# A change to a kernel

A Trainium2 kernel in raw Bass. Each change is traced through the code before it is run; then its result is given, and at the end why.

## The inputs

From the reference program:

~~~python
D_MODEL = 1024
BATCH = 1
SEQ = 256
DEPTH = 2
N_A = DEPTH // 2
N_B = DEPTH - N_A
LRU_WIDTH = D_MODEL
LRU_HEADS = 8
LRU_BLOCK = LRU_WIDTH // LRU_HEADS
LRU_CONV = 4
LRU_C = 8.0
N_HEADS = 8
HEAD_DIM = D_MODEL // N_HEADS
Q_BLOCK = 128
D_FF = 3 * D_MODEL
FFN_CONV = 3
DN_ALPHA = (2 * DEPTH) ** 0.25
DN_BETA = (8 * DEPTH) ** -0.25
LN_EPS = 1e-5
GRID_W = 64
CTX_LEN = 256
A_GROUPS = 4
A_GROUP_DIM = 128
A_WIDTH = A_GROUPS * A_GROUP_DIM
B_WIDTH = 512
CONV_WIDTH = 31
CONV_PAD = (CONV_WIDTH - 1) // 2
AB_IN = A_WIDTH + 2 * B_WIDTH
AB_MIX = A_WIDTH + B_WIDTH
C_HEADS = 4
C_KV_HEADS = 2
C_GROUP = C_HEADS // C_KV_HEADS
C_HEAD_DIM = 128
C_WIDTH = C_HEADS * C_HEAD_DIM
C_KV_WIDTH = C_KV_HEADS * C_HEAD_DIM
D_HEADS = 4
D_NOPE = 128
D_ROPE = 64
D_V = 128
Q_LORA = 384
KV_LORA = 256
D_WIDTH = D_HEADS * D_V
CD_IN = C_WIDTH + 2 * C_KV_WIDTH + Q_LORA + KV_LORA + D_ROPE
CD_MIX = C_WIDTH + D_WIDTH
ROPE_THETA = 10000.0
N_GROUPS = 4
EXPERTS_PER_GROUP = 8
TOP_K = 2
def setup_inputs(seed=0):
    out = dict(first_inputs(seed))
    for name, value in second_inputs(seed + 1).items():
        if name != "x":
            out[name + "_2"] = value
    return out
def setup_inputs(seed=0):
    import zlib
    import numpy as np
    out = dict(_drawn_inputs(seed))
    spreads = {}
    factors = {'lru_b_in': 3.617,
     'lru_conv_b': 4.266,
     'lru_b_gates': 8.0,
     'lru_b_out': 6.014,
     'ffn_conv_b': 6.565,
     'ctx_2': 3.014,
     'norm_mix_g_2': 3.889,
     'conv_b_2': 7.22,
     'conv_norm_g_2': 5.1,
     'q_norm_g_2': 8.0,
     'k_norm_g_2': 8.0,
     'cq_norm_g_2': 8.0,
     'ckv_norm_g_2': 8.0,
     'router_grp_b_2': 8.0,
     'router_exp_b_2': 5.64}
    for name, (base, spread) in spreads.items():
        noise = np.random.default_rng([zlib.crc32(name.encode()), seed]).standard_normal(out[name].shape)
        drawn = base * np.exp(spread * noise) if base else spread * noise
        out[name] = __import__('jax').numpy.asarray(drawn.astype(out[name].dtype))
    for name, factor in factors.items():
        out[name] = (out[name] * factor).astype(out[name].dtype)
    return out
~~~

## The kernel

This version passes the check below. Parts that the changes do not touch are left out, as marked.

~~~python
from contextlib import ExitStack
import numpy as np
import concourse.bass as bass
from concourse import mybir
ALU = mybir.AluOpType
ACT = mybir.ActivationFunctionType
AX = mybir.AxisListType
F32 = mybir.dt.float32
BF16 = mybir.dt.bfloat16
I32 = mybir.dt.int32
ds = bass.ds
P = 128
D = 1024
KT = D // P
S = 256
N2 = 2 * S
NH = 8
FF = 3 * D
CH = 512
NJ = FF // CH
MJ = CH // P
SLOTS = 6
MSLOTS = 6
PAIRS = 7
ALPHA = (2 * 2) ** 0.25
LN_EPS = 1e-5
RMS_EPS = 1e-6
NE = 32
B = 64
NTOK = [2 * S, S]
NBLK = [2 * (((2 * n + NE * B) // B + 1) // 2) for n in NTOK]
CONV = 31
PADC = CONV // 2
GRID_W = 64
LN_MEAN, LN_STD, LN_VAR = 0, 2, 3
VEC = {}
# ... lines 37 to 46 left out
NVEC = _at
TAB = {}
# ... lines 49 to 56 left out
NTAB = _at
def tables():
# ... lines 59 to 70 left out
    both = lambda a: a.reshape(2, P, S).transpose(1, 0, 2).reshape(P, 2 * S)
# ... lines 72 to 84 left out
    put("iota", np.tile(p, (P, 1)).astype(np.float64))
    put("thresh", np.tile(np.arange(8) * B, (P, 1)).astype(np.float64))
# ... lines 87 to 89 left out
    def __init__(self, eng, sem):
        self.eng, self.sem, self.n, self.turn, self.per, self.start = eng, sem, 0, None, 0, 0
    def mark(self, ins):
        self.n += 1
        ins.then_inc(self.sem, 1)
        return self.n
    def wait(self, n):
        if self.turn is None:
            self.eng.wait_ge(self.sem, n)
        else:
            self.eng.wait_ge(self.sem, self.turn * self.per + n)
    def __call__(self, ins):
        self.wait(self.mark(ins))
    def loop(self, turn, per):
        self.turn, self.per, self.start = turn, per, self.n
    def end_loop(self, turns=None):
        assert self.n - self.start == self.per, (self.n - self.start, self.per)
        self.turn = None
        if turns is not None:
            self.n = self.start + self.per * turns
def build(nc, a):
    ctx = ExitStack()
    with ctx:
        def sb(name, shape, dt=F32):
            return ctx.enter_context(nc.sbuf_tensor(name, shape, dt))
        def sem(name):
            return ctx.enter_context(nc.semaphore(name))
        def sems(name, n):
            return [sem(f"{name}{i}") for i in range(n)]
        ring = sb("ring", [P, MSLOTS + 2, KT * CH])
        X = sb("X", [P, KT, N2])
# ... lines 121 to 137 left out
        T = ctx.enter_context(nc.psum_tensor("T", [P, 8, 512], F32))
        def tabv(name, n, off=0, rows=P):
            return tab[0:rows, TAB[name] + off:TAB[name] + off + n]
        def vc(name, i=0, n=1):
            return vec[:, VEC[name] + i:VEC[name] + i + n]
        ident, ones = tabv("ident", P), tabv("ones", P)
        def flat(t):
            return t[:, :, :].rearrange("p a n -> p (a n)")
        def part(t, off, *dims):
            n = int(np.prod(dims))
            v = flat(t)[:, off:off + n]
            if len(dims) == 2:
                return v.rearrange("p (a b) -> p a b", a=dims[0])
            if len(dims) == 3:
                return v.rearrange("p (a b c) -> p a b c", a=dims[0], b=dims[1])
            return v
        x1 = X[:, :, 0:S]
        NO_ROW = max(NBLK) * B
        y_rows = nc.dram_tensor("y_rows", (NO_ROW + P, D), F32, kind="Internal").ap()
        def cols(w, n0, n):
            return w[:, n0:n0 + n].rearrange("(k p) n -> p k n", p=P)
        chunks, c0 = [], {}
        slot_of, nth, prev, _users = [], [], [], {}
        def add(name, sources, slots):
            c0[name] = len(chunks)
            for src, s_ in zip(sources, slots, strict=True):
                c = len(chunks)
                chunks.append(src)
                slot_of.append(s_)
                users = _users.setdefault(s_, [])
                prev.append(users[-1] if users else None)
                users.append(c)
                nth.append(len(users))
        def ffn_slots(a0, a1):
            return [x for j in range(NJ) for x in ((a0, a1)[j % 2], (a0, a1)[j % 2] + 1, 4, 4, 5)]
# ... lines 173 to 187 left out
        def slot(c, k=KT, n=CH):
            return ring[:, slot_of[c], 0:k * n].rearrange("p (k n) -> p k n", k=k)
        def mslot(s, k=KT, n=CH):
            return ring[:, s, 0:k * n].rearrange("p (k n) -> p k n", k=k)
        w_landed = sems("w_landed", SLOTS)
# ... lines 193 to 203 left out
        def bank(u, n=2 * S):
            return T[:, u % 4, 0:n]
        def pair(u):
            return T[:, u % 4, :].rearrange("p (a n) -> p a n", a=2)
        def take(pe, u):
            if u >= 4:
                pe.wait_ge(free[u % 4], u // 4)
        def got(eng, u):
            eng.wait_ge(full[u % 4], u // 4 + 1)
        def read(eng, u):
            eng.wait_ge(free[u % 4], u // 4 + 1)
# ... lines 215 to 228 left out
        def pipelined(n, base):
            order = [("a", 0), ("a", 1)]
            for i in range(n):
                order.append(("b", i))
                if i >= 1:
                    order.append(("c", i - 1))
                if i + 2 < n:
                    order.append(("a", i + 2))
            order.append(("c", n - 1))
            return order, {key: base + j for j, key in enumerate(order)}
# ... lines 239 to 257 left out
        r = {k: sem(k) for k in (
            "ge", "gx", "m_ready", "dest", "planned", "zeroed", "m_full", "sg", "hm", "hT_full", "hT", "xT", "tr",
            "y_full", "m_act", "oh", "oh_own", "y_to", "y_all", "cb", "gw", "gw_full", "gw_out", "y_last")}
        for k, n in (("landed", MSLOTS), ("a_even", 4), ("a_odd", 4), ("y_out", 2), ("y_sc", 2), ("y_st", 4), ("cg", 4)):
            r[k] = sems(k, n)
        cd_sq, cd_qk, cd_n, cd_rot = sem("cd_sq"), sem("cd_qk"), sem("cd_n"), sem("cd_rot")
        so_m, so_n = sem("so_m"), sem("so_n")
        block = ctx.enter_context(nc.Block())
        N_CONST, N_LATE = 1, 5
        att_order, att_u = pipelined(NH, u0["att"])
        so_order, so_u = pipelined(16, u0["soft"])
        def first_turn(eng, l):
            return 1 + eng.value_load(plan[0:1, 0, 0:1], min_val=NE // 2 - 1, max_val=NBLK[0] // 2 - 1) if l else 0
        def final_turn(eng, l, t0):
            return t0 + eng.value_load(plan[0:1, l, 0:1], min_val=NE // 2 - 1, max_val=NBLK[l] // 2 - 1)
        def turn_of_layer(i, t0, l):
            return i if l == 0 else nc.s_assert_within(i - t0, 0, NBLK[l] // 2 - 1, skip_runtime_bounds_check_because=
                                                       "the loop runs from t0 over at most that many turns")
# ... lines 276 to 284 left out
        U = part(S2, 0, 4, 2, S + 2 * PADC)
        fa = part(H, 0, 4, 4, 256)
        hrow = part(S2, 0, 4, D)
        yb = part(S1, 3072, 2, 512)
        xgT, sg, hm, hT = part(S1, 0, 8, P), part(S1, 1024, 2, 256), part(S1, 1536, 2, 256), part(S1, 2048, 2, 256)
        onehot = part(S1, 2560, 4, P)
        gwT, y_last = part(S1, 0, 512), part(S1, 3072, D)
        g0, g1 = part(H, 0, 4, D), part(S3, 0, 4, D)
        qk, vC, cq = part(S1, 0, 4, 512), part(S1, 2048, 4, 256), part(S1, 3072, 3, S)
# ... lines 294 to 298 left out
        def kt8(t, k, n=S):
            return t[:, k, 0:n]
        TT = [NTOK[l] // P for l in range(2)]
        nsq0 = [0, 4, 6, 10, 14, 18]
        ACT_F = ACT.Identity
        @block.sync
        def _(sp_):
# ... lines 306 to 319 left out
            def static(c):
                if prev[c] is not None:
                    released(prev[c])
                src = chunks[c]
                k, n = src.shape[1], src.shape[2]
                sp_.dma_start(slot(c, k, n), src).then_inc(w_landed[slot_of[c]], 16)
            def ffn(l):
# ... lines 327 to 331 left out
                def load(i, p, j, peeled=False):
                    src = (up[:, :, ds(i * (2 * CH) + p * CH, CH)], up[:, :, ds(i * (2 * CH) + (p * CH + FF), CH)],
                           mw[:, :, ds(i * (4 * CH) + 2 * p * CH, CH)], mw[:, :, ds(i * (4 * CH) + (2 * p + 1) * CH, CH)],
                           down[:, ds(i * (2 * MJ) + p * MJ, MJ), :])[j]
                    c = base + 5 * p + j
                    if peeled:
                        released(prev[c])
                    else:
                        released(prev[c + 10], i - 1)
                    sp_.dma_start(slot(c, src.shape[1], src.shape[2]), src).then_inc(w_landed[slot_of[c]], 16)
                def pair_of_turns(i, peeled=False):
                    load(i, 0, 0, peeled)
                    if not peeled:
                        load(i - 1, 1, 3)
                    for p, j in ((0, 1), (0, 2), (0, 4), (1, 0), (0, 3), (1, 1), (1, 2), (1, 4)):
                        load(i, p, j, peeled)
# ... lines 348 to 351 left out
            def moe(l):
                weights = (a["exp_w_gate"], a["exp_w_up"], a["exp_w_down"])
                def load(m, w, at=None, sem_=None):
                    if m % 3 == 2:
                        src, dst_ = w.rearrange("e (c p a) n -> p (e c) (a n)", c=2, p=P), mslot(m, 2, 2 * D)
                    else:
                        src, dst_ = w.rearrange("e (p k) n -> p (e k n)", p=P), ring[:, m if at is None else at, :]
                    sp_.dma_start(dst_, src).then_inc(r["landed"][m] if sem_ is None else sem_, 16)
                even, odd = r["a_even"][2 * l:2 * l + 2], r["a_odd"][2 * l:2 * l + 2]
                for m in (3, 4, 5, 2, 0, 1):
                    released(max(c for c in _users[m] if c < before_moe[l]))
                    load(m, weights[m % 3][l][m // 3:m // 3 + 1], sem_=even[m] if m < 2 else None)
                t0 = first_turn(sp_, l)
                for j, u in ((1, (u0["out_ab"] + 7, so_u["c", 15])[l]), (0, u0[f"rows{l}"] + 2 * TT[l] - 1)):
                    sp_.wait_ge(full[u % 4], u // 4 + 1)
                    load(j, weights[j][l][2:3], MSLOTS + j, odd[j])
                sp_.wait_ge(r["planned"], l + 1)
                tl = final_turn(sp_, l, t0)
                def expert_of(i, s):
                    at = turn_of_layer(i, t0, l)
                    return sp_.value_load(plan[0:1, l, ds(at * 2 + (1 + s), 1)], min_val=0, max_val=NE - 1)
                def gate_up(i, e):
                    sp_.wait_ge(r["m_full"], 2 * i + 2)
                    for j in range(2):
                        load(3 + j, weights[j][l][ds(e, 1)])
                def gate_up_first(i, e, at, sems_):
                    for j in range(2):
                        load(j, weights[j][l][ds(e, 1)], at + j, sems_[j])
                def turn(i, at, sems_):
                    gate_up_first(i + 1, expert_of(i + 1, 0), at, sems_)
                    a0, b0 = expert_of(i, 0), expert_of(i, 1)
                    gate_up(i, b0)
                    down(i, 0, a0)
                    down(i, 1, b0)
                def late_turn(i):
                    a0, b0 = expert_of(i, 0), expert_of(i, 1)
                    gate_up(i, b0)
                    down(i, 0, a0)
                    e = expert_of(i + 1, 0)
                    sp_.wait_ge(r["m_full"], 2 * i + 3)
                    gate_up_first(i + 1, e, 0, even)
                    down(i, 1, b0)
                def down(i, s, e):
                    sp_.wait_ge(r["y_full"], 2 * i + (s + 1))
                    load(3 * s + 2, weights[2][l][ds(e, 1)])
                sp_.wait_ge(r["m_full"], 2 * t0 + 3)
                turn(t0 + 1, 0, even)
                with sp_.Fori(1, PAIRS) as q:
                    turn(t0 + 2 * q, MSLOTS, odd)
                    turn(t0 + 2 * q + 1, 0, even)
                with sp_.Fori(t0 + 2 * PAIRS, tl) as i:
                    late_turn(i)
                a0, b0 = expert_of(tl, 0), expert_of(tl, 1)
                gate_up(tl, b0)
                down(tl, 0, a0)
                down(tl, 1, b0)
                if l == 0:
                    sp_.wait_ge(r["y_full"], tl * 2 + 4)
            half = CH // 2
            sp_.dma_start(slot(0)[:, :, 0:half], chunks[0][:, :, 0:half]).then_inc(s_first, 16)
# ... lines 412 to 424 left out
        def _(pe):
            def landed(c):
                pe.wait_ge(w_landed[slot_of[c]], 16 * nth[c])
            def dense(c, n_tiles, rhs, u, width, k_tiles=KT, n=CH, m0=0, ready=None):
                w = slot(c, k_tiles, n)
                per = 512 // width
                for m in range(n_tiles):
                    if m % per == 0:
                        take(pe, u + m // per)
                    for k in range(k_tiles):
                        if m == 0 and ready is not None:
                            pe.wait_ge(ready[0], ready[1] + k + 1)
                        ins = pe.matmul(bank(u + m // per)[:, (m % per) * width:(m % per + 1) * width],
# ... lines 438 to 441 left out
            def quarter_sums(x, n, start, stop, bank_=7):
                for q in range(4):
                    ins = pe.matmul(T[32 * q:32 * q + 32, bank_, 0:n // 4], ones[:, 0:32], x[:, q * n // 4:(q + 1) * n // 4],
                                    start=start, stop=stop)
                return ins
            def spread(n, bank_=6):
                for q in range(4):
                    ins = pe.matmul(T[:, bank_, q * n // 4:(q + 1) * n // 4], ident[:, 32 * q:32 * q + 1].to_broadcast([P, P]),
                                    std[:, 1, 0:n // 4], start=True, stop=True)
                return ins
            def keep_busy(n, bank_=5):
                for _ in range(n):
                    pe.matmul(T[:, bank_, :], zb[:, 0:P], zb[:, :], start=True, stop=True)
            def layer_norm(i):
# ... lines 456 to 461 left out
                ins.then_inc(ln_mean, 1)
                keep_busy(5)
                for k in range(KT):
                    if k % 2 == 0:
# ... lines 466 to 474 left out
                else:
                    keep_busy(6)
                pe.wait_ge(ln_rs, i + 1)
                spread(S, LN_STD).then_inc(ln_bc, 1)
                keep_busy(4, 1)
            def ffn(l):
                base = c0[f"ffn{l}"]
                with pe.Fori(0, NJ // 2) as i:
                    for p in range(2):
                        ca, cb, cd = (base + 5 * p + j for j in (0, 1, 4))
                        wa, wb, wd = slot(ca), slot(cb), slot(cd, MJ, D)
                        def up(m):
                            pe.wait_ge(f_conv, i * 8 + (4 * p + 24 * l + m + 1))
                            for h, w in ((0, wa), (1, wb)):
                                for k in range(KT):
                                    if p == 0 and m == 0 and h == 0:
                                        pe.wait_ge(x_ready, 16 * l + k + 1)
                                    ins = pe.matmul(T[:, m % 2, h * S:(h + 1) * S], w[:, k, m * P:(m + 1) * P],
                                                    x1[:, k, :], start=(k == 0), stop=(k == KT - 1))
                            ins.then_inc(f_full, 1)
                        def down(m):
                            pe.wait_ge(g_ready, i * 8 + (4 * p + 24 * l + m + 3))
                            for d in range(KT):
                                ins = pe.matmul(T[:, 4 + d // 2, (d % 2) * S:(d % 2 + 1) * S], wd[:, m, d * P:(d + 1) * P],
                                                gT[:, m % 2, :], start=False, stop=False, skip_group_check=True)
                            ins.then_inc(g_used, 1)
# ... lines 501 to 520 left out
                        ins.then_inc(mod_turned, 1)
            def norm_sums(r, k_tiles=KT, n=N2, sq=S1, off=0):
                for k in range(k_tiles):
                    if k % 2 == 0:
                        pe.wait_ge(n_sq, nsq0[r] + k // 2 + 1)
                    ins = quarter_sums(sq[:, off + k, 0:n], n, k == 0, k == k_tiles - 1)
                ins.then_inc(n_ms, 1)
            def norm_spread(r, n=N2):
                pe.wait_ge(n_rs, r + 1)
                spread(n).then_inc(n_bc, 1)
            def norm(r, k_tiles=KT, n=N2, sq=S1, off=0):
                norm_sums(r, k_tiles, n, sq, off)
                keep_busy(6)
                norm_spread(r, n)
                keep_busy(6)
            def route(l):
                tt = TT[l]
                u = u0[f"logit{l}"]
                take(pe, u)
# ... lines 540 to 548 left out
                for t in range(tt):
                    for hf in range(2):
# ... lines 551 to 555 left out
                        ins.then_inc(full[u % 4], 1)
                keep_busy(8)
                pe.wait_ge(r["m_ready"], l + 1)
                m_ = rt[:, 0:tt * NE].rearrange("p (t e) -> p t e", t=tt)
# ... lines 560 to 572 left out
            def experts(l):
                t0 = first_turn(pe, l)
                if l == 0:
                    pe.sem_inc(r["m_full"], 2)
                    pe.sem_inc(r["y_full"], 2)
                def turn_tokens(i):
                    pe.wait_ge(r["xT"], 2 * i + 1)
                    pe.wait_ge(r["oh"], i + 1)
                    for k in range(KT):
                        for t in range(TT[l]):
                            ins = pe.matmul(T[:, 6 + k // 4, (k % 4) * P:(k % 4 + 1) * P],
                                            hrow[:, t, k * P:(k + 1) * P], onehot[:, t, :],
                                            start=(t == 0), stop=(t == TT[l] - 1))
                    ins.then_inc(r["tr"], 1)
                def up(i, s, at, sems_, nth_):
                    for j in range(2):
                        pe.wait_ge(sems_[j], 16 * nth_)
                    pe.wait_ge(r["xT"], 2 * i + (s + 2))
                    w = ring[:, at:at + 2, :]
                    for k in range(KT):
                        for c in range(2):
                            ins = pe.matmul(T[c * B:(c + 1) * B, s, :].rearrange("p (g n) -> p g n", g=2),
                                            xgT[:, k, s * B:(s + 1) * B],
                                            w[:, :, k * CH + c * 256:k * CH + (c + 1) * 256],
                                            start=(k == 0), stop=(k == KT - 1))
                    ins.then_inc(r["m_full"], 1)
                def turn_hidden(i, s):
                    pe.wait_ge(r["hm"], 2 * i + (s + 1))
                    for j in range(2):
                        ins = pe.transpose(T[:, 2, j * P:(j + 1) * P], hm[:, s, j * P:(j + 1) * P], ident)
                    ins.then_inc(r["hT_full"], 1)
                def down(i, s):
                    pe.wait_ge(r["landed"][3 * s + 2], 16 * i + 16)
                    pe.wait_ge(r["m_act"], 2 * i + (s + 1))
                    pe.wait_ge(r["hT"], 2 * i + (s + 1))
                    wd = mslot(3 * s + 2, MJ, D)
                    for f in range(MJ):
                        off = (f % 2) * P + (f // 2) * B
                        for n in range(2):
                            ins = pe.matmul(T[n * B:(n + 1) * B, 4 + s, :], hT[:, s, off:off + B],
                                            wd[:, f, n * 512:(n + 1) * 512], start=(f == 0), stop=(f == MJ - 1))
                    ins.then_inc(r["y_full"], 1)
                for j in range(1, 5):
                    if 2 * TT[l] >= j:
                        read(pe, u0[f"rows{l}"] + 2 * TT[l] - j)
                even, odd, second = r["a_even"][2 * l:2 * l + 2], r["a_odd"][2 * l:2 * l + 2], r["landed"][3:5]
                turn_tokens(t0)
                up(t0, 0, 0, even, 1)
                pe.wait_ge(r["planned"], l + 1)
                ql = final_turn(pe, l, 0)
                tl = t0 + ql
                def turn(i, at, sems_, nth_):
                    turn_hidden(i, 0)
                    turn_tokens(i + 1)
                    up(i, 1, 3, second, i + 1)
                    down(i, 0)
                    turn_hidden(i, 1)
                    up(i + 1, 0, at, sems_, nth_)
                    down(i, 1)
                with pe.Fori(0, PAIRS) as q:
                    turn(t0 + 2 * q, MSLOTS, odd, q + 1)
                    turn(t0 + 2 * q + 1, 0, even, q + 2)
                with pe.Fori(2 * PAIRS, ql) as q:
                    turn(t0 + q, 0, even, q - (PAIRS - 2))
                def last_down(s):
                    pe.wait_ge(r["landed"][3 * s + 2], 16 * tl + 16)
                    pe.wait_ge(r["m_act"], 2 * tl + 2)
                    pe.wait_ge(r["hT"], 2 * tl + (s + 1))
                    wd = mslot(3 * s + 2, MJ, D)
                    for f in range(MJ):
                        off = (f % 2) * P + (f // 2) * B
                        for n in range(2):
                            ins = pe.matmul(T[s * B:(s + 1) * B, 4 + n, :], hT[:, s, off:off + B],
                                            wd[:, f, n * 512:(n + 1) * 512], start=(f == 0), stop=(f == MJ - 1))
                    ins.then_inc(r["y_full"], 1)
                turn_hidden(tl, 0)
                up(tl, 1, 3, second, tl + 1)
                last_down(0)
                turn_hidden(tl, 1)
                pe.wait_ge(r["gw"], l + 1)
                for t in range(TT[l]):
                    ins = pe.transpose(T[:, 3, t * P:(t + 1) * P], onehot[:, t, :], ident)
                ins.then_inc(r["gw_full"], 1)
                last_down(1)
            def combine(l):
                def gathered(v, k, out):
                    for t in range(2):
                        ins = pe.matmul(out[:, t * P:(t + 1) * P], g0[:, 2 * v + t, k * P:(k + 1) * P], ident,
                                        start=False, stop=False, skip_group_check=True)
                    return ins
                def from_last(v, k, out, start):
                    pe.wait_ge(r["y_last"], 3 * l + 2 + k // 4)
                    return pe.matmul(out, y_last[:, k * P:(k + 1) * P], gwT[:, v * S:(v + 1) * S],
                                     start=start, stop=False, skip_group_check=True)
                pe.wait_ge(r["gw_out"], l + 1)
                for v in range(TT[l] // 2):
                    u = u0[f"comb{l}"] + 4 * v
                    pe.wait_ge(r["cb"], 4 * l + 2 * v + 2)
                    if v == 0:
                        for j in range(2):
                            take(pe, u + j)
                            pe.matmul(bank(u + j), zb[:, 0:P], zb[:, :], start=True, stop=False, skip_group_check=True)
                            for i in range(2):
                                gathered(v, 2 * j + i, pair(u + j)[:, i, :])
                    for j in range(4):
                        if v > 0 or j >= 2:
                            take(pe, u + j)
                        for i in range(2):
                            out = pair(u + j)[:, i, :]
                            ins = from_last(v, 2 * j + i, out, v > 0 or j >= 2)
                            if v > 0 or j >= 2:
                                ins = gathered(v, 2 * j + i, out)
                        ins.then_inc(full[(u + j) % 4], 1)
            pe.wait_ge(s_x, 16)
            pe.wait_ge(s_zero, 1)
            pe.wait_ge(s_first, 16)
            dense(0, 2, lambda k: x1[:, k, :], u0["lru_x"], S)
            landed(0)
            dense(0, 2, lambda k: x1[:, k, :], u0["lru_x"] + 1, S, m0=2)
            landed(1)
            dense(1, 4, lambda k: x1[:, k, :], u0["lru_x"] + 2, S)
            landed(2)
            dense(2, 2, lambda k: x1[:, k, :], u0["lru_y0"], S)
            landed(4)
            for h in range(8):
                u = u0["gates"] + h
                take(pe, u)
                pe.wait_ge(xbr_ready, h + 1)
                for j in range(2):
# ... lines 702 to 704 left out
            dense(2, 2, lambda k: x1[:, k, :], u0["lru_y1"], S, m0=2)
            landed(3)
            dense(3, 4, lambda k: x1[:, k, :], u0["lru_y1"] + 1, S)
            for j in range(2):
                landed(5 + j)
                dense(5 + j, 4, lambda k: kt8(hy, k), u0["lru_out"] + 2 * j, S,
                      ready=(hy_ready, 0) if j == 0 else None)
# ... lines 712 to 715 left out
            for j in range(2):
                landed(c0["kv"] + j)
                dense(c0["kv"] + j, 4, lambda k: x1[:, k, :], u0["k"] + 2 * j, S,
                      ready=(x_ready, 8) if j == 0 else None)
            for j in range(2):
                c = c0["kv"] + 2 + j
                landed(c)
                for t in range(2):
                    u = u0["v"] + 2 * j + t
# ... lines 725 to 729 left out
            for j in range(2):
                landed(c0["q"] + j)
                dense(c0["q"] + j, 4, lambda k: x1[:, k, :], u0["q"] + 2 * j, S)
            keep_busy(12)
            read(pe, u0["q"] + 3)
            read(pe, u0["v"] + 3)
# ... lines 736 to 756 left out
            for j in range(2):
                c = c0["attn_out"] + j
                landed(c)
                dense(c, 4, lambda k: kt8(oT, k), u0["attn_out"] + 2 * j, S)
            layer_norm(2)
            ffn(1)
            layer_norm(3)
            pe.wait_ge(s_late, 16 * N_LATE)
            keep_busy(20)
            norm(0)
            c, u = c0["in_ab"], u0["in_ab"]
            landed(c)
            landed(c + 1)
            for m in range(4):
                for j in range(2):
                    dense(c + j, 1, lambda k: H[:, k, :], u + 2 * m + j, N2, m0=m,
                          ready=(h_ready, 0) if m + j == 0 else None)
            landed(c + 2)
            dense(c + 2, 4, lambda k: H[:, k, :], u + 8, N2)
            read(pe, u0["in_ab"] + 11)
# ... lines 777 to 795 left out
            c, u = c0["out_ab"], u0["out_ab"]
            landed(c)
            landed(c + 1)
            read(pe, u0["dft2"] + 3)
            def out_ab(m, tiles):
                for k in tiles:
                    if k >= 4:
                        pe.wait_ge(yb_ready, k - 3)
                    rhs = S1[:, k, :] if k < 4 else S3[:, k - 4, :]
                    ins = pe.matmul(bank(u + m), slot(c + m // 4)[:, k, (m % 4) * P:(m % 4 + 1) * P], rhs,
                                    start=(k == 0), stop=(k == KT - 1))
                return ins
            for m in range(4):
                take(pe, u + m)
                out_ab(m, range(4))
                if m == 1:
                    norm_sums(1, 4, sq=S1, off=4)
                if m == 2:
                    norm_spread(1)
# ... lines 815 to 824 left out
            u, c = u0["in_cd"], c0["in_cd"]
            landed(c)
            dense(c, 4, lambda k: H[:, k, 0:S], u, S, ready=(h_ready, 16))
            landed(c + 1)
            dense(c + 1, 2, lambda k: H[:, k, :], u + 2, N2)
            for t in range(4):
# ... lines 831 to 842 left out
            u = u0["in_cd2"]
            landed(c + 2)
            dense(c + 2, 3, lambda k: H[:, k, 0:S], u, S)
            dense(c + 2, 1, lambda k: H[:, k, :], u + 2, N2, m0=3)
# ... lines 847 to 853 left out
            u = u0["in_cd3"]
            landed(c + 3)
            dense(c + 3, 1, lambda k: H[:, k, :], u, N2, n=192)
            take(pe, u + 1)
# ... lines 858 to 872 left out
            u, c = u0["uq"], c0["uq"]
            landed(c)
            pe.wait_ge(cd_n, 1)
            wq = slot(c, 3, 768)
# ... lines 877 to 899 left out
            u, c = u0["ukv"], c0["ukv"]
            landed(c)
            pe.wait_ge(cd_n, 2)
            wk = slot(c, 2, D)
# ... lines 904 to 943 left out
            for j in range(2):
                c = c0["out_cd"] + j
                landed(c)
                dense(c, 4, lambda k: kt8(oo, k), u0["out_cd"] + 2 * j, S)
            norm(4, n=S)
# ... lines 949 to 953 left out
        def _(act):
            own = Chain(act, act_own)
            A = nc.scalar.activation
            def layer_norm(i):
                nc.scalar.preload_act_table(ACT.Sqrt)
                for j in range(4):
                    act.wait_ge(ln_xc, 4 * i + j + 1)
                    A(lsq[:, 2 * j:2 * j + 2, :], lxc[:, 2 * j:2 * j + 2, :], ACT.Square).then_inc(ln_sq, 1)
                act.wait_ge(ln_var, i + 1)
                A(std[:, 0, 0:S // 4], T[:, LN_VAR, 0:S // 4], ACT.Sqrt, scale=1.0 / D, bias=LN_EPS).then_inc(ln_std, 1)
                for k in range(KT):
                    act.wait_ge(ln_nrm, 8 * i + k + 1)
                    A(x1[:, k, :], lns[:, k, :], ACT_F, bias=vc("ln_b", 8 * i + k)).then_inc(x_ready, 1)
            def ffn(l):
                nc.scalar.preload_act_table(ACT.Gelu_apprx_tanh)
                with act.Fori(0, NJ // 2) as i:
                    for t, m in ((t, t % 4) for t in range(8)):
# ... lines 971 to 981 left out
                        if m == 3:
                            act.wait_ge(mod_sum, i * 2 + (t // 4 + NJ * l + 1))
                            A(mrow, T[:, 2, :], ACT.Copy).then_inc(mod_row, 1)
            def norm(r, src, k_tiles=KT, n=N2, sq=S1, off=0, wait=None, shift=None, table=None):
                nc.scalar.preload_act_table(ACT.Sqrt)
                for j in range(k_tiles // 2):
                    if wait is not None:
                        wait(2 * j + 1)
                    A(sq[:, off + 2 * j:off + 2 * j + 2, 0:n], src[:, 2 * j:2 * j + 2, 0:n],
                      ACT.Square).then_inc(n_sq, 1)
                act.wait_ge(n_ms, r + 1)
# ... lines 993 to 1004 left out
            def evac(u, out, n=512, rows=P, in_=None, scale=1.0, func=ACT_F, bias=0.0):
                got(act, u)
                A(out, bank(u, n)[0:rows, :] if in_ is None else in_, func, scale=scale, bias=bias)\
                    .then_inc(free[u % 4], 1)
            def route(l):
                tt = TT[l]
                for j in range(2 * tt):
                    u = u0[f"rows{l}"] + j
                    evac(u, hrow[:, j // 2, :].rearrange("p (k q) -> p k q", k=KT)[:, :, (j % 2) * 64:(j % 2 + 1) * 64],
                         in_=bank(u).rearrange("p (q k) -> p k q", k=KT))
                act.wait_ge(r["ge"], l + 1)
                A(rt[:, 992:992 + 5 * tt], rt[:, 992:992 + 5 * tt], ACT.Exp).then_inc(r["gx"], 1)
            def experts(l):
# ... lines 1018 to 1020 left out
                ql = final_turn(act, l, 0)
                tl = t0 + ql
                if l == 0:
                    for s in range(4):
                        act.sem_inc(r["y_st"][s], 32 * (2 * PAIRS + 1))
                    act.sem_inc(r["m_act"], 2)
                act.wait_ge(r["zeroed"], 16 * 5)
                def gate(i, s):
                    act.wait_ge(r["m_full"], 2 * i + (s + 3))
                    A(sg[:, s, :], T[:, s, 0:256], ACT.Silu).then_inc(r["sg"], 1)
                def hand_over(q, s, first=False):
                    i = t0 + q
                    if not first:
                        act.wait_ge(r["y_sc"][s], 16 * q + 32 * PAIRS * l)
                    act.wait_ge(r["y_full"], 2 * i + (s + 3))
                    A(yb[:, s, :], T[:, 4 + s, :], ACT.Copy).then_inc(r["m_act"], 1)
                    act.wait_ge(r["m_act"], 2 * i + (s + 3))
                    act.sem_inc(r["y_out"][l], 1)
                def store(q, s):
                    i = t0 + q
                    act.wait_ge(r["y_sc"][s], 32 * PAIRS * (l + 1))
                    act.wait_ge(r["y_st"][2 * l + s], 32 * q + 32)
                    act.wait_ge(r["y_full"], 2 * i + (s + 3))
                    A(yb[:, s, :], T[:, 4 + s, :], ACT.Copy).then_inc(r["m_act"], 1)
                    act.wait_ge(r["m_act"], 2 * i + (s + 3))
                    at = nc.s_assert_within(q, 2 * PAIRS, NBLK[l] // 2 - 1, skip_runtime_bounds_check_because=
                                            "the loop runs over at most that many turns")
                    for n in range(2):
                        act.dma_start(y_rows[ds(at * (2 * B) + s * B, B), n * 512:(n + 1) * 512],
                                      yb[n * B:(n + 1) * B, s, :]).then_inc(r["y_st"][2 * l + s], 16)
                def turn(q, out, **how):
                    gate(t0 + q, 1)
                    out(q, 0, **how)
                    gate(t0 + q + 1, 0)
                    out(q, 1, **how)
                gate(t0, 0)
                turn(0, hand_over, first=True)
                with act.Fori(1, 2 * PAIRS) as q:
                    turn(q, hand_over)
                with act.Fori(2 * PAIRS, ql) as q:
                    turn(q, store)
                for s in range(2):
                    act.wait_ge(r["y_st"][2 * l + s], 32 * ql + 32)
                act.sem_inc(r["y_all"], 1)
                gate(tl, 1)
                act.wait_ge(r["y_full"], 2 * tl + 3)
                A(y_last[0:B, :].rearrange("p (n f) -> p n f", n=2), T[0:B, 4:6, :], ACT.Copy).then_inc(r["y_last"], 1)
                act.wait_ge(r["gw_full"], l + 1)
                A(gwT[:, 0:TT[l] * P], T[:, 3, 0:TT[l] * P], ACT.Copy).then_inc(r["gw_out"], 1)
                act.wait_ge(r["y_full"], 2 * tl + 4)
                for n in range(2):
                    A(y_last[B:P, n * 512:(n + 1) * 512], T[B:P, 4 + n, :], ACT.Copy).then_inc(r["y_last"], 1)
                act.wait_ge(r["y_last"], 3 * l + 3)
                act.sem_inc(r["m_act"], 2)
            act.dma_start(x1, a["xT"].rearrange("(k p) n -> p k n", p=P)).then_inc(s_x, 16)
            act.wait_ge(s_const, 16 * N_CONST)
            act.dma_start(tab[:, :], a["tab"]).then_inc(s_tab, 16)
            act.wait_ge(s_sp, 1)
            A(sp[:, 1, :], sp[:, 0, :], ACT.Exp, scale=-1.0).then_inc(s_sp, 1)
            act.wait_ge(s_const, 16 * N_CONST)
            A(cs[:, :], vc("c", 0, 16), ACT.Sigmoid).then_inc(s_cs, 1)
            for i in range(4):
                u = u0["lru_x"] + i
                got(act, u)
                for j in range(2):
                    m = 2 * i + j
                    ins = A(xp[:, m, :], pair(u)[:, j, :], ACT_F, bias=vc("lru_b_in", 8 + m))
                ins.then_inc(free[u % 4], 1)
            def gelu_branch(i, u):
                got(act, u)
                for j in range(2):
                    m = 2 * i + j
                    ins = A(ybr[:, m, :], pair(u)[:, j, :], ACT.Gelu_apprx_tanh, bias=vc("lru_b_in", m))
                ins.then_inc(free[u % 4], 1)
            gelu_branch(0, u0["lru_y0"])
            for h in range(8):
                u = u0["gates"] + h
                got(act, u)
                A(gi[:, h, :], pair(u)[:, 0, :], ACT.Sigmoid, bias=vc("lru_b_gates", h))
                A(gr[:, h, :], pair(u)[:, 1, :], ACT.Sigmoid, bias=vc("lru_b_gates", 8 + h))\
                    .then_inc(free[u % 4], 1)
            read(act, u0["gates"] + 7)
            act.wait_ge(s_sp, 3)
            for k in range(8):
                A(av[:, k, :], gr[:, k, :], ACT.Exp, scale=sp[:, 6, k:k + 1])
                A(m2[:, k, :], gr[:, k, :], ACT.Exp, scale=sp[:, 7, k:k + 1]).then_inc(a_ready, 1)
            act.wait_ge(m2_ready, 1)
            A(m2[:, :, :], m2[:, :, :], ACT.Sqrt).then_inc(mult_ready, 1)
            for i in range(1, 4):
                gelu_branch(i, u0["lru_y1"] + i - 1)
            for j in range(4):
                u = u0["lru_out"] + j
                got(act, u)
                for h in range(2):
# ... lines 1115 to 1153 left out
            for g in range(4):
                evac(u0["dft2"] + g, S1[:, g, :])
            norm(1, S3, 4, sq=S1, off=4, wait=lambda k: act.wait_ge(yc_ready, k + 1), table=ACT.Silu)
            for m in range(4):
                act.wait_ge(yn_ready, m + 1)
# ... lines 1159 to 1219 left out
        def _(dve):
            own = Chain(dve, dve_own)
            V = nc.vector
            STT = V.scalar_tensor_tensor
            def layer_norm(i):
                dve.wait_ge(ln_mean, i + 1)
                for j in range(4):
                    STT(out=lxc[:, 2 * j:2 * j + 2, :], in0=T[:, LN_MEAN:LN_MEAN + 1, 0:S].to_broadcast([P, 2, S]), scalar=-1.0 / D,
                        in1=lns[:, 2 * j:2 * j + 2, :], op0=ALU.mult, op1=ALU.add).then_inc(ln_xc, 1)
                dve.wait_ge(ln_std, i + 1)
                V.reciprocal(std[:, 1, 0:S // 4], std[:, 0, 0:S // 4]).then_inc(ln_rs, 1)
                dve.wait_ge(ln_bc, i + 1)
                dve.wait_ge(ln_xc, 4 * i + 4)
                for k in range(KT):
                    STT(out=lns[:, k, :], in0=lxc[:, k, :], scalar=vc("ln_g", 8 * i + k), in1=T[:, LN_STD, 0:S],
                        op0=ALU.mult, op1=ALU.mult).then_inc(ln_nrm, 1)
            def residual(units, i):
                for j, u in enumerate(units):
                    got(dve, u)
                    for h in range(2):
                        k = 2 * j + h
                        ins = STT(out=lns[:, k, :], in0=x1[:, k, :], scalar=ALPHA, in1=pair(u)[:, h, :],
                                  op0=ALU.mult, op1=ALU.add)
                    ins.then_inc(free[u % 4], 1)
# ... lines 1244 to 1272 left out
                        def tap(h, w, shift):
                            cw = 3 * 48 * l + w * 48 + 24 * h + t
                            return STT(out=hab[:, b, h, shift:S], in0=T[:, b, h * S:(h + 1) * S - shift],
                                       scalar=vec[:, ds(i * 8 + (VEC["ffn_conv_w"] + cw), 1)],
                                       in1=hab[:, b, h, shift:S], op0=ALU.mult, op1=ALU.add)
# ... lines 1278 to 1289 left out
                def mod_result(i, p):
                    dve.wait_ge(mod_turned, i * 2 + (p + NJ * l + 1))
                    bias = vec[:, ds(i * 16 + (8 * p + VEC["mod_b"] + 48 * l), 8)]
                    sums = T[:, 3, :].rearrange("p (m j v n) -> p j m v n", m=4, j=2, v=2)
                    for j in range(2):
                        ins = V.tensor_tensor(modv[:, l, ds(i * 16 + (8 * p + 4 * j), 4), :], sums[:, j, :, :, 0],
                                              bias[:, 4 * j:4 * j + 4].unsqueeze(2).to_broadcast([P, 4, 2]),
                                              ALU.add)
                    ins.then_inc(mod_out, 1)
                def pair_of_turns(i, more):
                    conv_groups(i, 0)
                    dve.wait_ge(mod_sum, i * 2 + (NJ * l + 1))
                    mod_steps(i, 1, 0, 10)
                    mod_result(i, 0)
                    conv_groups(i, 1)
                    if more:
                        dve.wait_ge(mod_sum, i * 2 + (NJ * l + 2))
                        mod_steps(i + 1, 0, 0, 10)
                    mod_result(i, 1)
# ... lines 1309 to 1321 left out
            def norm(r, gain, n=N2, out=H, q=None):
                dve.wait_ge(n_std, r + 1)
                V.reciprocal(std[:, 1, 0:n // 4], std[:, 0, 0:n // 4]).then_inc(n_rs, 1)
                dve.wait_ge(n_bc, r + 1)
                for k in range(KT):
                    for v in range(n // S):
                        ins = STT(out=out[:, k, v * S:(v + 1) * S], in0=X[:, k, v * S:(v + 1) * S],
                                  scalar=gain(k, v), in1=T[:, 6, v * S:(v + 1) * S], op0=ALU.mult, op1=ALU.mult)
                    ins.then_inc(n_nrm, 1)
            def add_gated(u, k, l, which, width, half_=None):
                for v in range(width // S):
                    src = bank(u)[:, v * S:(v + 1) * S] if half_ is None else pair(u)[:, half_, :]
                    ins = STT(out=X[:, k, v * S:(v + 1) * S], in0=src, scalar=modv[:, l, which * 8 + k, v:v + 1],
                              in1=X[:, k, v * S:(v + 1) * S], op0=ALU.mult, op1=ALU.add)
                return ins
            rel = rt[:, 720:728]
            def rows(l, turn, n):
                step = 4 // TT[l]
                for t in range(TT[l]):
                    oh = onehot[:, t, :]
                    V.tensor_scalar(oh, tabv("iota", P), rel[:, t:t + 1], None, ALU.is_equal)\
                        .then_inc(r["oh_own"], step)
                    dve.wait_ge(r["oh_own"], (0 if turn is None else turn * 5) + (n + step * (t + 1)))
                    ins = STT(out=oh, in0=tabv("iota", P), scalar=rel[:, 4 + t:5 + t], in1=oh, op0=ALU.is_equal,
                              op1=ALU.add)
                ins.then_inc(r["oh"], 1)
            def tokens(i, s):
                if s == 0:
                    dve.wait_ge(r["tr"], i + 1)
                V.tensor_copy(xgT[:, :, s * B:(s + 1) * B],
                              T[:, 6:8, :].rearrange("p a (k n) -> p (a k) n", k=4)[:, :, s * B:(s + 1) * B])\
                    .then_inc(r["xT"], 1)
            def route(l):
                tt = TT[l]
                if l == 0:
                    dve.sem_inc(r["xT"], 1)
                n = tt * NE
                v3 = lambda off, w: rt[:, off:off + tt * w].rearrange("p (t e) -> p t e", t=tt)
                M, oh1, oh2, tmp = v3(0, NE), v3(128, NE), v3(256, NE), v3(384, NE)
                ge, gap = v3(992, 4), v3(992 + 4 * tt, 1)
# ... lines 1362 to 1370 left out
                G, E = lgp[:, :, 0:4], lg[:, :, 4:36]
# ... lines 1372 to 1461 left out
            def tmp_th(nth):
                return rt[:, 384:384 + NE * nth].rearrange("p (e j) -> p e j", e=NE)
            def experts(l):
# ... lines 1465 to 1467 left out
                def gated(i, s):
                    dve.wait_ge(r["sg"], 2 * i + (s + 1))
                    paired = lambda v: v.rearrange("p (q a) -> p a q", a=2)
                    V.tensor_tensor(hm[:, s, :].rearrange("p (a q) -> p a q", a=2), paired(sg[:, s, :]),
                                    paired(T[:, s, 256:512]), ALU.mult).then_inc(r["hm"], 1)
                def hidden(i, s):
                    dve.wait_ge(r["hT_full"], 2 * i + (s + 1))
                    V.tensor_copy(hT[:, s, :], T[:, 2, 0:256]).then_inc(r["hT"], 1)
                tt, nx = TT[l], (NBLK[l] - NE) // 2
                late, bound = rt[:, 968:968 + nx], rt[:, 976:977]
# ... lines 1478 to 1511 left out
            def combine(l):
                tt = TT[l]
                v3 = lambda off: rt[:, off:off + tt]
                w1, w2 = v3(740), v3(744)
                for t in range(tt):
                    dve.wait_ge(r["cg"][t], 32 * (l + 1))
                    own(V.tensor_scalar(g0[:, t, :], g0[:, t, :], w1[:, t:t + 1], None, ALU.mult))
                    STT(out=g0[:, t, :], in0=g1[:, t, :], scalar=w2[:, t:t + 1], in1=g0[:, t, :],
                        op0=ALU.mult, op1=ALU.add).then_inc(r["cb"], 1)
                for v in range(tt // 2):
                    for j in range(4):
                        u = u0[f"comb{l}"] + 4 * v + j
                        got(dve, u)
                        for i in range(2):
                            k = 2 * j + i
                            ins = STT(out=X[:, k, v * S:(v + 1) * S], in0=pair(u)[:, i, :],
                                      scalar=modv[:, l, 40 + k, v:v + 1], in1=X[:, k, v * S:(v + 1) * S],
                                      op0=ALU.mult, op1=ALU.add)
                        ins.then_inc(free[u % 4], 1)
# ... lines 1531 to 1631 left out
            def gated(m):
                u = u0["in_ab"] + 2 * m + 1
                got(dve, u)
                read(dve, u - 1)
                ins = V.tensor_tensor(U[:, m, :, PADC:PADC + S], pair(u),
                                      S1[:, 4 + m, :].rearrange("p (a n) -> p a n", a=2), ALU.mult)
                ins.then_inc(free[u % 4], 1)
                read(dve, u)
            def tap(m, t):
                y = S3[:, m, :].rearrange("p (a n) -> p a n", a=2)
                w = vc("conv_w", 4 * t + m)
                if t == 0:
                    ins = V.tensor_scalar(y, U[:, m, :, 0:S], w, vc("conv_b", m), ALU.mult, ALU.add)
                else:
                    own.wait(last[m])
                    ins = STT(out=y, in0=U[:, m, :, t:t + S], scalar=w, in1=y, op0=ALU.mult, op1=ALU.add)
                if t < CONV - 1:
                    last[m] = own.mark(ins)
                else:
                    ins.then_inc(yc_ready, 1)
# ... lines 1652 to 1797 left out
def kernel(**inputs):
# ... lines 1799 to 1803 left out
    def tiles(v):
        return v.reshape(-1, 128).T
# ... lines 1806 to 1824 left out
    aps = {k: nc.dram_tensor("in_" + k, v.shape, _mybir.dt.from_np(v.dtype), kind="ExternalInput").ap()
           for k, v in arrays.items()}
    aps["out"] = nc.dram_tensor("out", (1024, 256), _mybir.dt.float32, kind="ExternalOutput").ap()
# ... lines 1828 to 1831 left out
~~~

## The check

Each version is built for the chip and then run in the instruction-level simulator with its race detector on. The run must end, and the outputs must be finite and agree with the reference within bounds. A version can fail by a data race, a semaphore race, a deadlock, NaN or inf, wrong values, a read of memory that it has not written, or a refusal by the build. The simulator fills memory that was never written with NaN and refuses most reads of bytes that still belong to an earlier tile.

## Change 1, to the kernel above

~~~diff
--- before.py
+++ after.py
@@ -634,26 +634,32 @@
                     turn(t0 + 2 * q + 1, 0, even, q + 2)
                 with pe.Fori(2 * PAIRS, ql) as q:
                     turn(t0 + q, 0, even, q - (PAIRS - 2))
-                def last_down(s):
-                    pe.wait_ge(r["landed"][3 * s + 2], 16 * tl + 16)
-                    pe.wait_ge(r["m_act"], 2 * tl + 2)
-                    pe.wait_ge(r["hT"], 2 * tl + (s + 1))
-                    wd = mslot(3 * s + 2, MJ, D)
-                    for f in range(MJ):
-                        off = (f % 2) * P + (f // 2) * B
-                        for n in range(2):
-                            ins = pe.matmul(T[s * B:(s + 1) * B, 4 + n, :], hT[:, s, off:off + B],
-                                            wd[:, f, n * 512:(n + 1) * 512], start=(f == 0), stop=(f == MJ - 1))
-                    ins.then_inc(r["y_full"], 1)
+                def last_down(s, f, n):
+                    ins = pe.matmul(T[s * B:(s + 1) * B, 4 + n, :], hT[:, s, (f % 2) * P + (f // 2) * B:][:, 0:B],
+                                    mslot(3 * s + 2, MJ, D)[:, f, n * 512:(n + 1) * 512],
+                                    start=(f == 0), stop=(f == MJ - 1))
+                    if f == MJ - 1 and n == 1:
+                        ins.then_inc(r["y_full"], 1)
                 turn_hidden(tl, 0)
+                keep_busy(10)
                 up(tl, 1, 3, second, tl + 1)
-                last_down(0)
-                turn_hidden(tl, 1)
                 pe.wait_ge(r["gw"], l + 1)
                 for t in range(TT[l]):
                     ins = pe.transpose(T[:, 3, t * P:(t + 1) * P], onehot[:, t, :], ident)
                 ins.then_inc(r["gw_full"], 1)
-                last_down(1)
+                turn_hidden(tl, 1)
+                pe.wait_ge(r["landed"][2], 16 * tl + 16)
+                pe.wait_ge(r["m_act"], 2 * tl + 2)
+                pe.wait_ge(r["hT"], 2 * tl + 1)
+                order = [(f, n) for f in range(MJ) for n in range(2)]
+                for f, n in order[0:2]:
+                    last_down(0, f, n)
+                pe.wait_ge(r["landed"][5], 16 * tl + 16)
+                pe.wait_ge(r["hT"], 2 * tl + 2)
+                for j in range(8):
+                    if j + 2 < 8:
+                        last_down(0, *order[j + 2])
+                    last_down(1, *order[j])
             def combine(l):
                 def gathered(v, k, out):
                     for t in range(2):
@@ -1063,10 +1069,10 @@
                     act.wait_ge(r["y_st"][2 * l + s], 32 * ql + 32)
                 act.sem_inc(r["y_all"], 1)
                 gate(tl, 1)
+                act.wait_ge(r["gw_full"], l + 1)
+                A(gwT[:, 0:TT[l] * P], T[:, 3, 0:TT[l] * P], ACT.Copy).then_inc(r["gw_out"], 1)
                 act.wait_ge(r["y_full"], 2 * tl + 3)
                 A(y_last[0:B, :].rearrange("p (n f) -> p n f", n=2), T[0:B, 4:6, :], ACT.Copy).then_inc(r["y_last"], 1)
-                act.wait_ge(r["gw_full"], l + 1)
-                A(gwT[:, 0:TT[l] * P], T[:, 3, 0:TT[l] * P], ACT.Copy).then_inc(r["gw_out"], 1)
                 act.wait_ge(r["y_full"], 2 * tl + 4)
                 for n in range(2):
                     A(y_last[B:P, n * 512:(n + 1) * 512], T[B:P, 4 + n, :], ACT.Copy).then_inc(r["y_last"], 1)
~~~

### Trace

1. The hunks, in order.
   - PE `experts`: `last_down(s)` becomes `last_down(s, f, n)`, one matmul with no waits. It touches `T[s*B:(s+1)*B, 4+n, :]` (banks 4 and 5), `hT`, ring slots 2 and 5, and `y_full`.
   - PE `experts`: `keep_busy(10)` is added after `turn_hidden(tl, 0)`, with default `bank_=5`.
   - PE `experts`: the wait on `gw` and the `onehot` transposes into bank 3 move ahead of `turn_hidden(tl, 1)`.
   - PE `experts`: the two last down products are interleaved, two matmuls apart, with waits on `landed[2]`, `m_act`, `hT` and `landed[5]` in front.
   - ACT `experts`: the wait on `gw_full` and the `gwT` copy move ahead of the first `y_last` copy.

2. Operands of the new `last_down`. `hT[:, s, (f % 2) * P + (f // 2) * B:][:, 0:B]` starts at 0, 128, 64, 192 for f = 0..3, each 64 wide. These are the old `off:off + B` columns. The weights are `mslot(3*s+2, MJ, D)[:, f, n*512:(n+1)*512]`, as before. The output is 64 partitions by 512 fp32, one bank. All are legal for TensorE.

3. Interleaving order. `order` is (0,0),(0,1),(1,0),(1,1),(2,0),(2,1),(3,0),(3,1). Expert 0 runs entries 0 and 1 first. Then j=0 runs entry 2 for expert 0 and entry 0 for expert 1. At j=5 expert 0 runs entry 7 and expert 1 entry 5. At j=6 and 7 only expert 1 runs, entries 6 and 7. Each performs all eight matmuls once, with f=3, n=1 last, so each increments `y_full` once and expert 0 does so first.

4. Do the interleaved accumulation groups clear each other's bits? Expert 0 writes partitions 0-63 of banks 4 and 5, expert 1 partitions 64-127. The Trainium skill's PSUM page bounds what `first_mm` clears to the bank times the 32-partition quadrants written. Quadrants 0,1 and 2,3 are disjoint, so neither group disturbs the other.

5. ACT's read during the tail. After `y_full` reaches 2*tl+3, ACT reads `T[0:B, 4:6, :]` while PE may still be in j=5..7 on partitions 64-127. The quadrants differ, and the same page says different quadrants of one bank may be accessed together. The upper half is read after 2*tl+4, which the last matmul of expert 1 gives. This suspicion closes.

6. Waits kept for the new tail. Slot 2 needs `landed[2] >= 16*tl+16`, present. Slot 5 needs `landed[5]`, present before the first expert-1 matmul. `hT` is waited at 2*tl+1 and then at 2*tl+2. `m_act >= 2*tl+2` stands before both. The tail matmuls are therefore guarded as before.

7. `keep_busy(10)`: what does it write? `pe.matmul(T[:, bank_, :], zb[:, 0:P], zb[:, :], start=True, stop=True)` with bank_ = 5 overwrites all 128 partitions and 512 columns of bank 5. In `experts`, bank 5 is the `T[:, 4 + s, :]` output of `down(i, 1)`. The last turn before the tail is i = tl-1, so `down(tl-1, 1)` leaves its product there.

8. Who reads that product? ACT's `turn(ql-1, ...)` runs `gate(tl-1, 1)`, `out(ql-1, 0)`, `gate(tl, 0)`, `out(ql-1, 1)`. The last one, whether `store` or `hand_over`, waits for `y_full >= 2*(tl-1)+4 = 2*tl+2` and then runs `A(yb[:, 1, :], T[:, 5, :], ACT.Copy).then_inc(r["m_act"], 1)`. This raises `m_act` to 2*tl+2 (a start of 2, then two per turn; for l=0, tl=15 this means 2 + 30 = 32).

9. What does PE wait on between `down(tl-1, 1)` and `keep_busy(10)`? Only `turn_hidden(tl, 0)`: `pe.wait_ge(r["hm"], 2*tl+1)`. That count comes from DVE `gated(tl, 0)`, whose printed wait is `sg >= 2*tl+1`. That in turn comes from `gate(tl, 0)` on ACT. By step 8, `gate(tl, 0)` comes before `out(ql-1, 1)` in ACT's queue. So the chain proves that the gate finished and says nothing of the later bank-5 read.

10. Could an earlier wait cover it? `down(tl-1, 1)` waited `m_act >= 2*(tl-1)+2 = 2*tl`, which covers the reads of turn tl-2 only. The first wait that covers the read of turn tl-1 is `pe.wait_ge(r["m_act"], 2 * tl + 2)`, and it now stands after `keep_busy`, after `up` and after the transposes. ACT cannot begin its read until `down(tl-1, 1)` completes. By then PE needs only two transposes before the filler, while ACT may also be waiting on `y_sc` or `y_st`. The DVE body of `experts` is partly left out, but the `gated` helper that gives `hm` is printed.

11. Consequence. PE's zero matmuls in bank 5 and ACT's read of `T[:, 5, :]` are unordered, on the same bank and all four quadrants. The PSUM page names this a collision. When the filler wins, the stored rows are zeros as well.

12. Elsewhere `keep_busy` uses default bank 5 while that bank is idle or owned by PE. Inside `route` its timing precedes the expert turns. Here the bank carries live data.

13. The `gw` wait before `turn_hidden(tl, 1)`. If DVE increments `gw` only after `hidden(tl, 1)`, whose wait is `hT_full >= 2*tl+2`, PE and DVE would wait on each other. The DVE lines that increment `gw` are left out, so this stays open. It lies after `keep_busy` in PE's queue in any case.

14. The ACT move. PE gives `gw_full` before the tail products, and ACT waits for it after `gate(tl, 1)`. `gate(tl, 1)` needs `m_full` from `up(tl, 1)`, issued earlier on PE. No cycle appears between these two. The `gwT` copy writes `part(S1, 0, 512)`, which overlaps `xgT` in `part(S1, 0, 8, P)`. The last reader of `xgT` is `up(tl, 1)`, issued before the transposes. MATMULs complete in program order, so `gw_full` covers that read.

15. Weighing. The unordered bank-5 write of step 9 exists on every schedule at the first layer's tail and comes before the open question of step 13. The expected first failure is a data race between PE's filler matmuls and ACT's copy out of bank 5, with wrong rows as its later effect.

Verdict before the run: it fails with a data race (chance of passing: 4 in 100).

### Result

The version failed with a data race.

~~~text
PsumBankConflict: PSUM bank conflict (core 0): Activation READ(T) and the earlier PE WRITE(T) both use PSUM bank 5, partitions 0-31, and nothing orders them: the earlier instruction is PE instruction #3809 and engine Activation is only synchronized with PE instructions through #3797.
Prior Instruction I-3690 :  PE Matmult out=[dt.float32@T_set+2560:[[4096, 128], [1, 512]]] in=[dt.bfloat16@zb_set:[[512, 128], [1, 512]], dt.bfloat16@zb_set:[[512, 128], [1, 128]]] start_tensor_calc=True stop_tensor_calc=True tile_size=(128, 128) tile_position=(0, 0) 
Current Instruction I-6257 : ACT Activation wait:S[y_full]>=R[Activation_tmp_6219] out=[dt.float32@S1_set+3584:[[4096, 128], [1, 512]]] in=[dt.float32@T_set+2560:[[4096, 128], [1, 512]], 0, 1, 0] func=ActivationFunctionType.Copy  update:S[m_act]++1
~~~

## Trying a fix

Step 9 found this. PE #3809 is one of the zero matmuls of `keep_busy(10)`, I-6257 the copy of `T[:, 5, :]` into `yb`. ACT is synchronized only through #3797. One cure is a filler bank whose readers PE's `hm` wait already covers; bank 0 is one.

~~~diff
--- before.py
+++ after.py
@@ -642,5 +642,5 @@
                         ins.then_inc(r["y_full"], 1)
                 turn_hidden(tl, 0)
-                keep_busy(10)
+                keep_busy(10, 0)
                 up(tl, 1, 3, second, tl + 1)
                 pe.wait_ge(r["gw"], l + 1)
~~~

`turn_hidden(tl, 0)` waits for `hm` from `gated(tl, 0)`, which read bank 0 after `gate(tl, 0)` had read it. Both readers are thus ordered before the filler, and no later printed expert step reads bank 0. No count changes. The main risk is the earlier `gw` wait: if the left-out DVE code raises it only after `hidden(tl, 1)`, a deadlock follows. Passing is still the likelier outcome. Chance of passing: 82 in 100.

The patched version passed the check.

The pass confirms that bank 0 is ordered for the filler and that the earlier `gw` wait, an open risk resting on left-out DVE lines, does not deadlock; the patched version was not run on a chip. The patch cures the fault and gives up nothing of the change. Putting the `m_act` wait ahead of the filler would also order it after the copy; that version was not run. The patch rests on DVE's calls of `gated` as well, which are left out: that the `hm` counts follow the turns is inferred, and the pass agrees with it. "no later printed expert step reads bank 0" is too wide: layer 1's `gate` does, after `up` rewrites it.

## Why change 1 failed

The deciding rule is on the Trainium skill's PSUM page: accesses by two engines to one bank and quadrant must be ordered. Before the change, `last_down` waited for `m_act >= 2*tl+2` before writing banks 4 and 5. A chip could meet this fault: an overlap raises `PSUM_COLLISION` and mostly gives the reader wrong data, and a filler that runs before the copy destroys the product. Chip behaviour here: not run.

The trace in hindsight. The forecast was right, by the real cause. Step 9 decided it, with steps 7, 8 and 10. The arithmetic of step 8 holds, 2 + 30 = 32 for `tl` = 15 included. One detail of step 10 is false: the first printed PE wait that is shown to cover the bank-5 read is not the `m_act` wait but the `hm >= 2*tl+2` wait in `turn_hidden(tl, 1)`, since that count follows `gate(tl, 1)`, which ACT runs after `out(ql-1, 1)`. It too stands after the filler, so the conclusion holds. Step 12 says bank 5 elsewhere is "idle or owned by PE" without testing each call, so it is a guess. That `keep_busy` elsewhere uses the default bank 5 is false of the printed `keep_busy(4, 1)` in `layer_norm`, which fills bank 1. Step 11's "zeros" rests on the contents of `zb`, whose fill is not printed. Step 13 left the `gw` order open; the patched version keeps that order, so it does not deadlock in the simulator. That version also keeps the interleaving and the ACT move, which agrees with steps 4, 5 and 14.

To carry over. When filler matmuls are added, list the last product in the filler's bank and each of its readers, and find waits ahead of the filler that follow those reads. A wait fed only by an instruction that stands before the read on the reader's queue does not cover it.
